# A change to a kernel

A Trainium2 kernel in Tile. Each change is traced through the code before it is run; then its result is given, and at the end why.

## The inputs

From the reference program:

~~~python
D_MODEL = 1024
BATCH = 1
SEQ = 1024
DEPTH = 1
DEC_BATCH = 8
DEC_SEQ = 4
PAST_LEN = 8192
PAGE_SIZE = 128
D_PLE = 256
MIX_A = 512
MIX_B = 512
N_HEADS_A = 4
HEAD_DIM_A = MIX_A // N_HEADS_A
CONV_W = 4
CHUNK_A = 64
S5_GROUP = 16
N_GROUPS_B = MIX_B // S5_GROUP
S5_STATE = 64
EPS = 1e-6
IN_COLS = 3 * MIX_A + 2 * N_HEADS_A + 2 * MIX_B
SPLIT_IDX = (MIX_A, 2 * MIX_A, 3 * MIX_A, 3 * MIX_A + N_HEADS_A,
             3 * MIX_A + 2 * N_HEADS_A, 3 * MIX_A + 2 * N_HEADS_A + MIX_B)
kernel_name = 'hymba_mlstm_s5_decode_step'
_first_inputs = setup_inputs
_narrow_inputs = setup_inputs
~~~

The reference program's inputs, by name, type and shape:

~~~text
x_prompt: float32 [1, 1024, 1024]
x_sample: float32 [8, 4, 1024]
p_prompt: float32 [1, 1, 1024, 256]
p_sample: float32 [1, 8, 4, 256]
state_mlstm_C: float32 [1, 8, 4, 128, 128]
state_mlstm_n: float32 [1, 8, 4, 128]
state_mlstm_m: float32 [1, 8, 4]
state_conv: float32 [1, 8, 3, 512]
state_s5_re: float32 [1, 8, 32, 64]
state_s5_im: float32 [1, 8, 32, 64]
ln_mix: float32 [1, 1024]
w_in: float32 [1, 1024, 2568]
b_igate: float32 [1, 4]
b_fgate: float32 [1, 4]
conv_w: float32 [1, 4, 512]
conv_b: float32 [1, 512]
w_q: float32 [1, 4, 128, 128]
w_k: float32 [1, 4, 128, 128]
w_v: float32 [1, 4, 128, 128]
ln_head: float32 [1, 512]
skip_a: float32 [1, 512]
s5_lam_re: float32 [1, 32, 64]
s5_lam_im: float32 [1, 32, 64]
s5_log_dt: float32 [1, 32, 64]
s5_B_re: float32 [1, 32, 64, 16]
s5_B_im: float32 [1, 32, 64, 16]
s5_C_re: float32 [1, 32, 16, 64]
s5_C_im: float32 [1, 32, 16, 64]
s5_D: float32 [1, 512]
w_glu: float32 [1, 512, 512]
b_glu: float32 [1, 512]
w_out: float32 [1, 1024, 1024]
w_ple: float32 [1, 256, 1024]
ln_ple: float32 [1, 1024]
w_ple_gate: float32 [1, 1024, 1024]
ln_final: float32 [1024]
~~~

## The kernel

This version passes the check below. Parts that the changes do not touch are left out, as marked.

~~~python
from contextlib import ExitStack
import concourse.bass as bass
import concourse.tile as tile
from concourse import mybir
from concourse.masks import make_identity
from concourse._compat import with_exitstack
F32 = mybir.dt.float32
F32R = mybir.dt.float32r
AF = mybir.ActivationFunctionType
ALU = mybir.AluOpType
MUL, ADD, SUB, MAX, MIN = ALU.mult, ALU.add, ALU.subtract, ALU.max, ALU.min
EPS = 1e-6
E1 = 2.718281828459045
PI_LO = 3.1415925
INV2PI = 0.15915494309189535
C2PI = (6.28125, 0.0019350051879882812, 3.01991598196e-07)
MAGIC = 12582912.0
GK = 0.7978845608028654
GC = 0.044715
NEG = -1.0e30
CH = ((0, 256), (256, 384), (640, 416))
FILL_A, FILL_B, FILL_C = 15500, 3600, 4400
LOC = tuple((c, 128 * (i - b)) for i, (c, b) in enumerate(((0, 0),) * 2 + ((1, 2),) * 3 + ((2, 5),) * 4))
@with_exitstack
def tile_hymba(ctx: ExitStack, tc: tile.TileContext, d: dict, o: list):
    nc = tc.nc
    (y_p, y_s, o_pC, o_pn, o_pm, o_pconv, o_pre, o_pim, o_sC, o_sn, o_sm, o_sconv, o_sre, o_sim) = o
    V, A, G, T = nc.vector, nc.scalar, nc.gpsimd, nc.tensor
    def dma(out, in_):
        nc.sync.dma_start(out, in_)
    def bcast(vec, n, parts=128):
        return bass.AP(tensor=vec.tensor, offset=vec.offset, ap=[[0, parts], [1, n]])
    const = ctx.enter_context(tc.tile_pool(name="const", bufs=1))
    dram = ctx.enter_context(tc.tile_pool(name="dram", bufs=1, space=bass.MemoryType.DRAM))
    ident = const.tile([128, 128], F32, name="ident")
    make_identity(nc, ident)
    mhalf = const.tile([128, 16], F32, name="mhalf")
    G.memset(mhalf, -0.5)
    ebase = const.tile([128, 32], F32, name="ebase")
    G.memset(ebase, E1)
    cols = const.tile([128, 112], F32, name="cols")
    def rsqrt(out, in_, scale, eps, tmp):
        n = in_.shape[-1]
        p = in_.shape[0]
        V.tensor_scalar(tmp, in_, scale, eps, op0=MUL, op1=ADD)
        G.tensor_tensor(out, tmp, mhalf[:p, :n], op=ALU.pow)
    d_z = dram.tile([8, 128, 1056], F32, name="d_z")
    d_m0 = [dram.tile([4, 128, 512], F32, name=f"d_m0{i}") for i in range(2)]
    d_m1 = dram.tile([4, 128, 256], F32, name="d_m1")
    psum1 = ctx.enter_context(ExitStack())
    psM = psum1.enter_context(tc.tile_pool(name="psM", bufs=2, space=bass.MemoryType.PSUM, reuse_waits="tile"))
    psT = psum1.enter_context(tc.tile_pool(name="psT", bufs=1, space=bass.MemoryType.PSUM, reuse_waits="tile"))
    psS = psum1.enter_context(tc.tile_pool(name="psS", bufs=2, space=bass.MemoryType.PSUM, reuse_waits="tile"))
    psN = psum1.enter_context(tc.tile_pool(name="psN", bufs=2, space=bass.MemoryType.PSUM, reuse_waits="tile"))
    psG = psum1.enter_context(tc.tile_pool(name="psG", bufs=1, space=bass.MemoryType.PSUM, reuse_waits="tile"))
    def pg(shape, name):
        return psG.tile(shape, F32, tag="gt", name=name)
    def pm(shape, name):
        return psM.tile(shape, F32, tag="mm", name=name)
    def pt(shape, name):
        return psT.tile(shape, F32, tag="tr", name=name)
    def pn(shape, name):
        return psN.tile(shape, F32, tag="nu", name=name)
    def pv(shape, name):
        return psS.tile(shape, F32, tag="sm", name=name)
    pA = ExitStack()
    pM = ExitStack()
    mlc = pM.enter_context(tc.tile_pool(name="mlc", bufs=1, side="right", reuse_waits="tile"))
    pxm = pM.enter_context(tc.tile_pool(name="pxm", bufs=1, side="right", reuse_waits="tile"))
    pw = pA.enter_context(tc.tile_pool(name="pw", bufs=1, reuse_waits="tile"))
    pa = pA.enter_context(tc.tile_pool(name="pa", bufs=1, reuse_waits="tile"))
    gpx = pA.enter_context(ExitStack())
    gp_ = gpx.enter_context(tc.tile_pool(name="gatep", bufs=1, reuse_waits="tile"))
    aTh = [pa.tile([128, 8, n], F32R, name=f"aTh{c}") for c, (_, n) in enumerate(CH)]
    aTl = [pa.tile([128, 8, n], F32R, name=f"aTl{c}") for c, (_, n) in enumerate(CH)]
    def wtile(src, kk, n, name, use=None):
        raw = pw.tile([128, kk, n], F32, tag="wraw", name=f"raw_{name}", bufs=2)
        if isinstance(src, list):
            off = 0
            for s in src:
                w = s.shape[-1]
                dma(raw[:, :, off:off + w], s)
                off += w
        else:
            dma(raw, src)
        if use is not None:
            use(raw)
        hi = pw.tile([128, kk, n], F32R, tag="whi", name=f"hi_{name}", bufs=3)
        lo = pw.tile([128, kk, n], F32R, tag="wlo", name=f"lo_{name}", bufs=3)
        with tc.high_priority():
            A.copy(hi, raw)
            lo_engine[0].tensor_tensor(lo, raw, hi.bitcast(F32), op=SUB)
        return hi, lo
    lo_engine = [G]
    def mm3(ps, wh, wl, xh, xl, first, last):
        T.matmul(ps, wh, xh, start=first, stop=False)
        T.matmul(ps, wh, xl, start=False, stop=False)
        T.matmul(ps, wl, xh, start=False, stop=last)
    w_in = d["w_in"][0]
    def wcols(c0, n, k0=0, k1=8):
        return w_in[k0 * 128:k1 * 128, c0:c0 + n].rearrange("(k p) m -> p k m", p=128)
    s5x = ExitStack()
    s5c = s5x.enter_context(tc.tile_pool(name="s5c", bufs=1, side="right", reuse_waits="tile"))
    xphase = ExitStack()
    xp = xphase.enter_context(tc.tile_pool(name="xp", bufs=1, side="right", reuse_waits="tile"))
    ln_row = xp.tile([128, 1024], F32, name="ln_row")
    def x_src(i):
        if i < 8:
            return d["x_prompt"][0, i * 128:(i + 1) * 128, :]
        return d["x_sample"].rearrange("b t e -> (b t) e")
    def x_load(i):
        xt = xp.tile([128, 1024], F32, tag="xt", name="xt", bufs=5)
        for q in range(1 if i else 2):
            w = 1024 if i else 512
            dma(xt[:128 if i < 8 else 32, w * q:w * q + w], x_src(i)[:, w * q:w * q + w])
        return xt
    def x_tile(i, xt):
        n = 128 if i < 8 else 32
        xn = xp.tile([128, 1024], F32, tag="xn", name="xn", bufs=4)
        ss = xp.tile([128, 1], F32, tag="ss", name="ss", bufs=3)
        rr = xp.tile([128, 2], F32, tag="rr", name="rr", bufs=3)
# ... lines 122 to 125 left out
        else:
            s2 = xp.tile([128, 2], F32, name="s2")
# ... lines 128 to 137 left out
        for q in range(2):
# ... lines 139 to 143 left out
            V.tensor_tensor(aTl[c][:, 4 * q:4 * q + 4, off:off + n], tp[:, :, :n], hi.bitcast(F32), op=SUB)
    def mtile_g(hi, lo, evac, name, cs=(0, 1, 2)):
        for c in cs:
            t0, n = CH[c]
            ps = pm([128, 416], f"ps_{name}")
            for k in range(8):
                mm3(ps[:, :n], hi[:, k, :], lo[:, k, :], aTh[c][:, k, :n], aTl[c][:, k, :n], k == 0, k == 7)
                if k < 7:
                    yield 3 * n
            with tc.high_priority():
                evac(c, t0, n, ps)
            yield 3 * n
    def mtile(hi, lo, evac, name, cs=(0, 1, 2)):
        for _ in mtile_g(hi, lo, evac, name, cs):
            pass
    NH = (264, 256)
    d_so = dram.tile([8, 128, 512], F32, name="d_so")
    mlc1 = mlc
    gates = mlc.tile([128, 8, 9], F32, name="gates")
    G.memset(gates, 0.0)
    bgr = mlc.tile([128, 8], F32, name="bgr")
    sos = mlc.tile([128, 128], F32, name="sos")
    def o_w(hh, kk, use=None):
        n = NH[hh]
        src = [wcols(1024 + 256 * hh, 256, 4 * kk, 4 * kk + 4)]
        if hh == 0:
            src.append(wcols(1536, 8, 4 * kk, 4 * kk + 4))
        return wtile(src, 4, n, f"o{hh}{kk}", use)
    def o_tile(hh, ws, i):
        for _ in o_tile_g(hh, ws, i):
            pass
    def o_tile_g(hh, ws, i):
        n = NH[hh]
        m = 128 if i < 8 else 32
        c, off = LOC[i]
        ps = pm([128, 264], "ps_o")
        for k in range(8):
            hi, lo = ws[k // 4]
            mm3(ps[:m, :n], aTh[c][:, k, off:off + m], aTl[c][:, k, off:off + m],
                hi[:, k % 4, :], lo[:, k % 4, :], k == 0, k == 7)
            if k < 7:
                yield 3 * n
        with tc.high_priority():
            if i < 8:
                sot = mlc1.tile([128, 256], F32, tag="sot", name="sot", bufs=2)
                A.activation(sot, ps[:, 0:256], AF.Tanh, scale=0.5)
                dma(d_so[i, :, 256 * hh:256 * hh + 256], sot)
            else:
                for h in range(2):
                    p0 = 32 * (2 * hh + h)
                    A.activation(sos[p0:p0 + 32, :], ps[:32, 128 * h:128 * h + 128], AF.Tanh, scale=0.5)
            if hh == 0:
                V.tensor_tensor(gates[:m, :, i], ps[:m, 256:264], bgr[:m], op=ADD)
        yield 3 * n
    def o_rest():
        aT8 = pw.tile([128, 8, 32], F32, tag="ztmp", name="aT8", bufs=2)
        V.tensor_tensor(aT8, aTh[2][:, :, 384:416].bitcast(F32), aTl[2][:, :, 384:416].bitcast(F32), op=ADD)
        ps = pm([128, 64], "po8")
        ws = []
        for kk in range(2):
            def use(raw):
                for k in range(4):
                    for j in range(4):
                        T.matmul(ps[32 * j:32 * j + 32], aT8[:, 4 * kk + k, :], raw[:, k, 64 * j:64 * j + 64],
                                 start=kk + k == 0, stop=4 * kk + k == 7)
            ws.append(o_w(1, kk, use))
        for j in range(4):
            p0 = 32 * (2 + j // 2)
            A.activation(sos[p0:p0 + 32, 64 * (j % 2):64 * (j % 2) + 64], ps[32 * j:32 * j + 32], AF.Tanh, scale=0.5)
        yield 1200
        for i in range(8):
            yield from o_tile_g(1, ws, i)
    def xs_w(j):
        return wtile(wcols(1544 + 128 * j, 128), 8, 128, f"xs{j}")
    d_us = [dram.tile([8, 16, 8, 144], F32, name=f"d_us{j}") for j in range(4)]
    xsj = {}
    def s5_x(j, c):
        for _ in s5_x_g(j, c):
            pass
    def s5_x_g(j, c):
        if c == 0:
            xs = s5c.tile([128, 8, 144], F32, tag="xs", name="xs", bufs=2)
# ... lines 226 to 228 left out
        xs = xsj[j]
        def evac(c, t0, n, ps):
            n8 = min(n, 1024 - t0)
            A.copy(xs[:, :, 8 + t0 // 8:8 + (t0 + n8) // 8], ps[:, :n8].rearrange("p (k s) -> p s k", s=8))
            if c == 2:
                v = ps[:, 384:416].rearrange("p (b t) -> p t b", t=4)
                A.copy(xs[:, 0:4, 0:8], v)
                A.copy(xs[:, 4:8, 136:144], v)
        yield from mtile_g(*xsw[j], evac, "xs", (c,))
# ... lines 238 to 259 left out
    rows = xp.tile([112, 128], F32, name="rows")
    for r0, src in (
        (0, d["s5_lam_re"][0].rearrange("(a b) p -> a (b p)", b=2)),
        (16, d["s5_lam_im"][0].rearrange("(a b) p -> a (b p)", b=2)),
        (32, d["s5_log_dt"][0].rearrange("(a b) p -> a (b p)", b=2)),
        (48, d["ln_head"][0].rearrange("(a b) -> a b", b=128)),
        (52, d["skip_a"][0].rearrange("(a b) -> a b", b=128)),
# ... lines 267 to 275 left out
    hcols = const.tile([128, 32], F32, name="hcols")
# ... lines 277 to 284 left out
    s5d = s5x.enter_context(tc.tile_pool(name="s5d", bufs=1, side="right", reuse_waits="tile"))
    s5t = ExitStack()
    s5p = s5t.enter_context(tc.tile_pool(name="s5p", bufs=1, side="right", reuse_waits="tile"))
    def st(n, name):
        return s5c.tile([128, n], F32, name=name)
# ... lines 290 to 307 left out
    A.activation(t1, rg, AF.Sin, scale=0.5)
    V.tensor_tensor(t1, t1, t1, op=MUL)
    V.tensor_scalar(er, t1, -2.0, 1.0, op0=MUL, op1=ADD)
    def normal(r, i):
        V.tensor_tensor(t1, r, r, op=MUL)
        V.tensor_tensor(t2, i, i, op=MUL)
        V.tensor_tensor(t1, t1, t2, op=ADD)
        V.tensor_scalar(t1, t1, -0.5, 1.5, op0=MUL, op1=ADD)
        V.tensor_tensor(r, r, t1, op=MUL)
        V.tensor_tensor(i, i, t1, op=MUL)
    def square(dr, di, r, i):
        V.tensor_tensor(t1, r, r, op=MUL)
        V.tensor_tensor(t2, i, i, op=MUL)
        V.tensor_tensor(dr, t1, t2, op=SUB)
        V.scalar_tensor_tensor(di, r, 2.0, i, op0=MUL, op1=MUL)
        normal(dr, di)
# ... lines 324 to 334 left out
    def cmul(eng, dr, di, ar, ai, br, bi, u1, u2):
        eng.tensor_tensor(u1, ar, br, op=MUL)
        eng.tensor_tensor(u2, ai, bi, op=MUL)
        eng.tensor_tensor(dr, u1, u2, op=SUB)
        eng.tensor_tensor(u1, ar, bi, op=MUL)
        eng.tensor_tensor(u2, ai, br, op=MUL)
        eng.tensor_tensor(di, u1, u2, op=ADD)
    pwr = s5c.tile([128, 16, 9], F32, name="pwr")
    pwi = s5c.tile([128, 16, 9], F32, name="pwi")
    cu1 = s5p.tile([128, 16, 8], F32, name="cu1")
    cu2 = s5p.tile([128, 16, 8], F32, name="cu2")
# ... lines 346 to 349 left out
    def bc(ap, n):
        return ap.unsqueeze(2).to_broadcast([128, ap.shape[1], n])
# ... lines 352 to 356 left out
    def base(l):
        return bas_r[:, 16 * l:16 * l + 16], bas_i[:, 16 * l:16 * l + 16]
    rAr, rAi = s5c.tile([128, 16, 8], F32, name="rAr"), s5c.tile([128, 16, 8], F32, name="rAi")
    rBr, rBi = s5c.tile([128, 16, 16], F32, name="rBr"), s5c.tile([128, 16, 16], F32, name="rBi")
# ... lines 361 to 385 left out
    Br = s5p.tile([128, 16, 16], F32, name="Br")
    Bi = s5p.tile([128, 16, 16], F32, name="Bi")
    for t_, s_ in ((Br, "s5_B_re"), (Bi, "s5_B_im")):
        dma(t_, d[s_][0].rearrange("(q g) p c -> (g p) q c", g=2))
    Bbr = s5p.tile([128, 16, 16], F32, name="Bbr")
    Bbi = s5p.tile([128, 16, 16], F32, name="Bbi")
    bu1 = s5p.tile([128, 16, 16], F32, name="bu1")
    bu2 = s5p.tile([128, 16, 16], F32, name="bu2")
    cmul(V, Bbr, Bbi, bc(gr, 16), bc(gi, 16), Br, Bi, bu1, bu2)
    Bs = s5c.tile([128, 33, 16], F32, name="Bs")
    V.memset(Bs[:, 32, :], 0.0)
    def stack(dst, re, im):
        for g2 in range(2):
            ph = slice(64 * g2, 64 * g2 + 64)
            A.copy(dst(slice(0, 64), g2), re[ph])
            A.copy(dst(slice(64, 128), g2), im[ph])
    stack(lambda ph, g2: Bs[ph, g2:32:2, :], Bbr, Bbi)
    Bj = s5d.tile([128, 32, 16], F32, name="Bj")
    pdr = s5d.tile([128, 32, 9], F32, name="pdr")
    pdi = s5d.tile([128, 32, 9], F32, name="pdi")
# ... lines 406 to 411 left out
    Cr = s5p.tile([128, 16, 16], F32, name="Cr")
    Ci = s5p.tile([128, 16, 16], F32, name="Ci")
    for t_, s_ in ((Cr, "s5_C_re"), (Ci, "s5_C_im")):
        for half in range(2):
            cn = s5p.tile([128, 2, 64], F32, tag="cn", name="cn", bufs=2)
# ... lines 417 to 421 left out
    Cs = s5d.tile([128, 32, 16], F32, name="Cs")
    Cj = s5d.tile([128, 32, 16], F32, name="Cj")
# ... lines 424 to 429 left out
    x0r = s5c.tile([128, 8, 16], F32, name="x0r")
    x0i = s5c.tile([128, 8, 16], F32, name="x0i")
    for t_, s_ in ((x0r, "state_s5_re"), (x0i, "state_s5_im")):
        sn_ = s5p.tile([128, 128], F32, tag="cn", name="sn_", bufs=2)
# ... lines 434 to 437 left out
    x0s = s5c.tile([128, 8, 32], F32, name="x0s")
    stack(lambda ph, g2: x0s[ph, :, g2:32:2], x0r, x0i)
    dsel = s5c.tile([128, 16], F32, name="dsel")
# ... lines 441 to 443 left out
    Dt = s5c.tile([128, 8], F32, name="Dt")
# ... lines 445 to 447 left out
    zt = s5p.tile([128, 512], F32, name="zt")
    V.memset(zt, 0.0)
    dK = dram.tile([8, 32, 4, 256], F32, name="dK")
    dma(dK[:, 0:16, :, 0:128].rearrange("u r i x -> u (r i) x"), zt)
    s5t.close()
    s5 = s5x.enter_context(tc.tile_pool(name="s5", bufs=1, side="right", reuse_waits="tile"))
    d_y = [dram.tile([16, 8, 4, 8, 32], F32, name=f"d_y{j}") for j in range(4)]
    d_ys = dram.tile([16, 32, 4, 8], F32, name="d_ys")
    ysm = s5c.tile([128, 32, 8], F32, name="ysm")
    fin = s5c.tile([128, 32], F32, name="fin")
    sfr = s5c.tile([128, 8, 16], F32, name="sfr")
    sfi = s5c.tile([128, 8, 16], F32, name="sfi")
    def table(dst, b1, b2, n, gs):
        def p4(t_):
            return t_[:, gs, 0:n].unsqueeze(3).to_broadcast([128, 4, n, 16])
        def b4(t_):
            return t_[:, gs].unsqueeze(2).to_broadcast([128, 4, n, 16])
        u1 = s5.tile([128, 4, 9, 16], F32, tag="u1", name="u1", bufs=1)
        u2 = s5.tile([128, 4, 9, 16], F32, tag="u2", name="u2", bufs=1)
        V.tensor_tensor(u1[:, :, :n], p4(pdr), b4(b1), op=MUL)
        V.tensor_tensor(u2[:, :, :n], p4(pdi), b4(b2), op=MUL)
        V.tensor_tensor(dst, u1[:, :, :n], u2[:, :, :n], op=ADD)
    def s5_in(u):
        wt = s5.tile([128, 4, 8, 16], F32, tag="wt", name="wt")
        table(wt, Bs, Bj, 8, slice(4 * u, 4 * u + 4))
        yield
        tp = pt([128, 4, 128], "tpW")
        for g in range(4):
            T.transpose(tp[:, g, :], wt[:, g].rearrange("p s c -> p (s c)"), ident)
        WV = s5.tile([128, 4, 128], F32, tag="WV", name="WV", bufs=1)
        A.copy(WV, tp)
        yield WV
    def s5_out(u):
        gs = slice(4 * u, 4 * u + 4)
        cs = s5.tile([128, 4, 9, 16], F32, tag="cs", name="cs", bufs=2)
# ... lines 483 to 489 left out
        ks = s5.tile([128, 128], F32, tag="ks", name="ks", bufs=1)
# ... lines 491 to 493 left out
        tz = pxm.tile([128, 4, 128], F32, tag="xm", name="tz", bufs=2)
        k0 = dK[u, 0:1, 0:1, 16:17]
        dma(tz, bass.AP(tensor=k0.tensor, offset=k0.offset, ap=[[16, 8], [256, 64], [1, 128]]))
        yield cs, tz
    def s5_rot(u):
        qs = slice(2 * u, 2 * u + 2)
        rtr = s5.tile([128, 2, 16, 8], F32, tag="rtr", name="rtr", bufs=2)
        rti = s5.tile([128, 2, 16, 8], F32, tag="rti", name="rti", bufs=2)
        u3 = s5.tile([128, 2, 16, 8], F32, tag="u3", name="u3")
        def fb(ap):
            return ap.unsqueeze(2).to_broadcast([128, 2, 16, 8])
        def cb(ap):
            return ap.unsqueeze(3).to_broadcast([128, 2, 16, 8])
# ... lines 507 to 511 left out
    def s5_run(u, WV, cs, tz, rtr, rti):
        q0 = 2 * u
        gb = 4 * (u % 2)
        us = s5.tile([128, 4, 144], F32, tag="us", name="us", bufs=2)
        dma(us, d_us[u // 2].rearrange("s c g n -> (s c) g n")[:, gb:gb + 4])
        y2 = s5.tile([128, 4, 128], F32, tag="y2", name="y2", bufs=1)
# ... lines 518 to 525 left out
        w = [s5.tile([128, 2, 128], F32, tag=f"w{i}", name=f"w{i}", bufs=1) for i in range(4)]
# ... lines 527 to 534 left out
        zr = s5.tile([128, 2, 128], F32, tag="zr", name="zr")
        zi = s5.tile([128, 2, 128], F32, tag="zi", name="zi")
# ... lines 537 to 540 left out
        xs_ = s5.tile([128, 4, 137], F32, tag="xs_", name="xs_", bufs=2)
        G.memset(xs_[:, :, 8], 0.0)
        A.copy(xs_[:, :, 0:8], x0s[:, :, 2 * q0:2 * q0 + 4].rearrange("p b g -> p g b"))
        v = [s5.tile([128, 2, 128], F32, tag=f"w{i}", name=f"v{i}", bufs=1) for i in range(4)]
# ... lines 545 to 564 left out
        for q, ps in enumerate(pys):
            sq = s5.tile([128, 2, 136], F32, tag="sq", name="sq", bufs=2)
# ... lines 567 to 576 left out
    def s5_final():
# ... lines 578 to 581 left out
        f1 = s5.tile([128, 8, 16], F32, tag="w0", name="f1")
        f2 = s5.tile([128, 8, 16], F32, tag="w1", name="f2")
# ... lines 584 to 589 left out
        for t_, dst, tag in ((sfr, o_sre, "w2"), (sfi, o_sim, "zr")):
            tp = pt([128, 128], "tpf")
            T.transpose(tp, t_.rearrange("p b q -> p (b q)"), ident)
            ob = s5.tile([128, 128], F32, tag=tag, name="ob", bufs=1)
# ... lines 594 to 598 left out
        ob = s5.tile([32, 128], F32, tag="w3", name="ob2")
# ... lines 600 to 603 left out
    def z_tile(c0, idx, name):
        for _ in z_tile_g(c0, idx, name):
            pass
    def z_tile_g(c0, idx, name, free=None):
        hi, lo = wtile(wcols(c0, 128), 8, 128, name)
        def evac(c, t0, n, ps):
            tz_ = pw.tile([128, 416], F32, tag="ztmp", name="ztmp", bufs=2)
            A.activation(tz_[:, :n], ps[:, :n], AF.Tanh, scale=0.5)
            if free is not None:
                zc = free.tile([128, 416], F32, tag="zc", name="zc", bufs=1)
                A.copy(zc[:, :n], ps[:, :n])
                ps = zc
            V.scalar_tensor_tensor(tz_[:, :n], tz_[:, :n], 1.0, ps[:, :n], op0=ADD, op1=MUL)
            dma(d_z[idx, :, t0:t0 + n], tz_[:, :n])
        yield from mtile_g(hi, lo, evac, name)
    SC = 128.0 ** -0.5
    colv = mlc.tile([128, 3, 32], F32, name="colv")
    scol = mlc.tile([96, 2, 4], F32, name="scol")
    senm = mlc.tile([128, 1], F32, name="senm")
    d_row = dram.tile([2, 4, 8, 128], F32, name="d_row")
    d_srow = dram.tile([3, 4, 32], F32, name="d_srow")
    cmask = mlc.tile([128, 128], F32, name="cmask")
    def gt_(shape, name):
        return gp_.tile(shape, F32, name=name)
    def gates_g():
# ... lines 629 to 649 left out
        rw = gp_.tile([32, 2, 128], F32, tag="rw", name="rw", bufs=1)
# ... lines 651 to 676 left out
        nM = gp_.tile([32, 2, 128], F32, tag="rw", name="nM", bufs=1)
# ... lines 678 to 684 left out
        A.activation(wl_, g_, AF.Exp, bias=nML)
        A.activation(en_, m_, AF.Exp, scale=-1.0)
# ... lines 687 to 707 left out
        def fl(ap):
            return ap.rearrange("p b t -> p (b t)")
# ... lines 710 to 733 left out
        for i in range(3):
            V.tensor_copy(scol[32 * i:32 * i + 32, 0, :], tp[:, 0, :])
            V.tensor_scalar(scol[32 * i:32 * i + 32, 1, :], tp[:, 1, :], SC, None, op0=MUL)
        dma(senm, d_srow[2].rearrange("h t -> (h t)").unsqueeze(1))
        yield
    def filler():
        yield from o_rest()
        for j in range(4):
            yield from z_tile_g(2056 + 128 * j, 4 + j, f"zs{j}", s5)
        for h in range(2):
            yield from z_tile_g(512 + 128 * h, h, f"zm{h}", s5)
    fill = filler()
    def take(cols):
        for n in fill:
            cols -= n
            if cols <= 0:
                break
    def prod(gen):
        with tc.high_priority():
            return next(gen)
    for j in range(1, 4):
# ... lines 755 to 757 left out
    wq = mlc.tile([128, 4, 128], F32, name="wq")
    wk = mlc.tile([128, 4, 128], F32, name="wk")
    wv = mlc.tile([128, 4, 128], F32, name="wv")
    for t_, nm in ((wq, "w_q"), (wk, "w_k"), (wv, "w_v")):
        dma(t_, d[nm][0].rearrange("h p e -> p h e"))
    Gm = mlc.tile([128, 4, 128], F32, name="Gm")
    scT = mlc.tile([128, 4, 24], F32, name="scT")
# ... lines 765 to 770 left out
    for h in range(4):
# ... lines 772 to 774 left out
        wT = pw.tile([128, 2, 128], F32, tag="wT", name="wT", bufs=1)
# ... lines 776 to 780 left out
    with tc.manual_schedule(engines={mybir.EngineType.PE}):
        gate = gates_g()
        ins = [s5_in(u) for u in range(8)]
        outs = [s5_out(u) for u in range(8)]
        prod(ins[0])
        WV = prod(ins[0])
# ... lines 787 to 791 left out
        for u in range(8):
# ... lines 793 to 800 left out
            if u < 7:
                WV = prod(ins[u + 1])
# ... lines 803 to 816 left out
    CG = ((0, 288), (256, 256), (512, 256), (768, 256))
    wg = []
    def glu_w():
        for k in range(0, 4, 2):
            raw = pw.tile([128, 2, 512], F32, tag="wraw", name="raw_g", bufs=2)
            dma(raw, d["w_glu"][0][128 * k:128 * k + 256, :].rearrange("(k p) m -> p k m", p=128))
            hi = pgw.tile([128, 2, 512], F32R, name=f"hi_g{k}")
            lo = pgw.tile([128, 2, 512], F32R, name=f"lo_g{k}")
            A.copy(hi, raw)
            G.tensor_tensor(lo, raw, hi.bitcast(F32), op=SUB)
            wg.extend((hi[:, i, :], lo[:, i, :]) for i in range(2))
    mX = []
    def glu():
        for c, (t0, n) in enumerate(CG):
            smp = n > 256
            yb = pxm.tile([128, 4, 8, 32], F32, tag="xm", name="yb", bufs=2)
            if smp:
                ysb = gl.tile([128, 4, 4, 8], F32, tag="ysb", name="ysb", bufs=1)
            for j in range(4):
                dma(yb[:, j].rearrange("p t n -> p (t n)"), d_y[j][:, :, c].rearrange("c g t n -> g c (t n)"))
                if smp:
                    dma(ysb[:, j].rearrange("p t b -> p (t b)"),
                        d_ys[:, 8 * j:8 * j + 8].rearrange("c g t b -> g c (t b)"))
            yf = yb.rearrange("p j t n -> p j (t n)")
            ys = [(0, 256, yf)]
            if smp:
                ys.append((256, 288, ysb.rearrange("p j t b -> p j (t b)")))
            yh = gl.tile([128, 4, 288], F32R, tag="yh", name="yh", bufs=2)
            yl = gl.tile([128, 4, 288], F32R, tag="yl", name="yl", bufs=2)
            for js in [slice(j, j + 1) for j in range(4)]:
                for a, b, v in ys:
                    h_ = yh[:, js, a:b]
                    A.activation(h_, v[:, js], AF.Copy, scale=0.5)
                    V.scalar_tensor_tensor(yl[:, js, a:b], v[:, js], 0.5, h_.bitcast(F32), op0=MUL, op1=SUB)
            zg = gl.tile([128, 4, 288], F32, tag="zg", name="zg", bufs=2)
            dma(zg[:, :, :256], d_z[4:8, :, t0:t0 + 256].rearrange("j p t -> p j t"))
            if smp:
                dma(zg[:, :, 256:288], d_z[4:8, :, 1024:1056].rearrange("j p t -> p j t"))
            for j in range(4):
                ps = pm([128, 288], "ps_g")
                for k in range(4):
                    hi, lo = wg[k]
                    mm3(ps[:, :n], hi[:, 128 * j:128 * j + 128], lo[:, 128 * j:128 * j + 128],
                        yh[:, k, :n], yl[:, k, :n], k == 0, k == 3)
                tg = gl.tile([128, 288], F32, tag="tg", name="tg", bufs=2)
                A.activation(tg[:, :n], ps[:, :n], AF.Tanh, scale=0.5, bias=bgl[:, j:j + 1])
                for a, b, v in ys:
                    V.scalar_tensor_tensor(tg[:, a:b], tg[:, a:b], 1.0, v[:, j], op0=ADD, op1=MUL)
                zv = zg[:, j, :256].rearrange("p (n t) -> p n t", t=8)
                G.tensor_tensor(zv, tg[:, :256].rearrange("p (t n) -> p n t", t=8), zv, op=MUL)
                if smp:
                    V.scalar_tensor_tensor(mt8[:, 4 + j].rearrange("p (b t) -> p b t", t=4),
                                           tg[:, 256:].rearrange("p (t b) -> p b t", t=4), 0.125,
                                           zg[:, j, 256:].rearrange("p (b t) -> p b t", t=4), op0=MUL, op1=MUL)
            if c == 3:
                dma(d_m1.rearrange("j p t -> p j t"), zg[:, :, :256])
            else:
                mh = pX.tile([128, 4, 256], F32R, tag="hTh", name=f"mXh{c}", bufs=3)
                mlo = pX.tile([128, 4, 256], F32R, tag="hTl", name=f"mXl{c}", bufs=3)
                A.activation(mh, zg[:, :, :256], AF.Copy, scale=0.125)
                V.scalar_tensor_tensor(mlo, zg[:, :, :256], 0.125, mh.bitcast(F32), op0=MUL, op1=SUB)
                mX.append((mh, mlo))
    gpx.close()
    mx = ExitStack()
    mg = pM.enter_context(ExitStack())
    mo = pM.enter_context(tc.tile_pool(name="mo", bufs=1, side="right", reuse_waits="tile"))
    pgw = mg.enter_context(tc.tile_pool(name="pgw", bufs=1, side="right", reuse_waits="tile"))
    ml = mx.enter_context(tc.tile_pool(name="ml", bufs=1, side="right", reuse_waits="tile"))
    xsm = mlc.tile([128, 4, 8, 7], F32, name="xsm")
    mt8 = mo.tile([128, 8, 32], F32, name="mt8")
    xcs = mlc.tile([128, 4, 32], F32, name="xcs")
    pcn = mlc.tile([128, 4, 27], F32, name="pcn")
    pnc = mlc.tile([128, 4], F32, name="pnc")
    def mtile_xm(h):
        hi, lo = wtile(wcols(128 * h, 128), 8, 128, f"xm{h}")
        xm = pxm.tile([128, 1027], F32, tag="xm", name="xm", bufs=2)
        V.memset(xm[:, 0:3], 0.0)
        def evac(c, t0, n, ps):
            n8 = min(n, 1024 - t0)
            A.copy(xm[:, 3 + t0:3 + t0 + n8], ps[:, :n8])
            if c == 2:
                A.copy(xsm[:, h, :, 3:7], ps[:, 384:416].rearrange("p (b t) -> p b t", t=4))
        V.tensor_copy(xsm[:, h, :, 0:3], scT[:, h, :].rearrange("p (b j) -> p b j", j=3))
        mtile(hi, lo, evac, "xm")
        V.tensor_copy(pcn[:, h, 0:24].rearrange("p (b j) -> p b j", j=3), xsm[:, h, :, 4:7])
        V.tensor_copy(pcn[:, h, 24:27], xm[:, 1024:1027])
        xc = ml.tile([128, 1024], F32, tag="xc", name="xc", bufs=2)
        A.activation(xc, xm[:, 0:1024], AF.Identity, bias=cvb[:, h:h + 1], scale=cvw[:, h:h + 1])
        for j in range(1, 4):
            V.scalar_tensor_tensor(xc, xm[:, j:j + 1024], cvw[:, 4 * j + h:4 * j + h + 1], xc, op0=MUL, op1=ADD)
        for q in range(2):
            tt_ = ml.tile([128, 512], F32, tag="sk", name="ctmp", bufs=2)
            A.activation(tt_, xc[:, 512 * q:512 * q + 512], AF.Tanh)
            V.scalar_tensor_tensor(xc[:, 512 * q:512 * q + 512], tt_, 1.0, xc[:, 512 * q:512 * q + 512],
                                   op0=ADD, op1=MUL)
        a_ = ml.tile([128, 2, 8, 4], F32, tag="csm", name="csm", bufs=1)
        A.activation(a_[:, 0], xsm[:, h, :, 0:4], AF.Identity, bias=cvb[:, h:h + 1], scale=cvw[:, h:h + 1])
        for j in range(1, 4):
            V.scalar_tensor_tensor(a_[:, 0], xsm[:, h, :, j:j + 4], cvw[:, 4 * j + h:4 * j + h + 1], a_[:, 0],
                                   op0=MUL, op1=ADD)
        A.activation(a_[:, 1], a_[:, 0], AF.Tanh)
        V.scalar_tensor_tensor(xcs[:, h, :].rearrange("p (b t) -> p b t", t=4), a_[:, 1], 1.0, a_[:, 0],
                               op0=ADD, op1=MUL)
        v1 = ml.tile([128, 8, 129], F32, tag="v1", name="v1", bufs=2)
        V.memset(v1[:, :, 128:129], 1.0)
        for t in range(2):
            ps = pv([128, 4, 128], "vps")
            for c in range(4):
                cc = 4 * t + c
                T.matmul(ps[:, c, :], xm[:, 3 + 128 * cc:131 + 128 * cc], wv[:, h, :], start=True, stop=True)
            A.copy(v1[:, 4 * t:4 * t + 4, 0:128], ps)
        return v1, xc
    def mlstm(h, v1, xc):
        Cst = None
        for t in range(2):
            sl = slice(512 * t, 512 * t + 512)
            gc = 8 * h + 4 * t
            nmb = mo.tile([128, 4, 128], F32, tag="nmb", name="nmb", bufs=2)
            dcb = mo.tile([128, 4, 128], F32, tag="dcb", name="dcb", bufs=2)
# ... lines 936 to 938 left out
            qp = mo.tile([128, 512], F32, tag="qp", name="qp", bufs=2)
# ... lines 940 to 942 left out
            xw = mo.tile([128, 4, 128], F32, tag="xw", name="xw", bufs=2)
# ... lines 944 to 957 left out
            qd = ml.tile([128, 4, 128], F32, tag="qd", name="qd", bufs=2)
            G.tensor_tensor(qd, qp.rearrange("p (c x) -> p c x", x=128), dcb, op=MUL)
            so4 = mo.tile([128, 4, 128], F32, tag="so4", name="so4", bufs=2)
            hs = so4
            dma(so4, d_so[4 * t:4 * t + 4, :, 128 * h:128 * h + 128].rearrange("c p v -> p c v"))
            qn = ml.tile([128, 4], F32, tag="qn", name="qn", bufs=2)
            for c in range(4):
# ... lines 965 to 969 left out
                Cn = ml.tile([128, 129], F32, tag="Cst", name="Cst", bufs=3)
# ... lines 971 to 981 left out
            sk = ml.tile([128, 512], F32, tag="sk", name="sk", bufs=2)
            A.mul(sk, xc[:, sl], skp[:, h:h + 1])
            V.scalar_tensor_tensor(sk, tp.rearrange("p c x -> p (c x)"), lnh[:, h:h + 1], sk, op0=MUL, op1=ADD)
            zt = mo.tile([128, 512], F32, tag="zt", name="zt", bufs=2)
# ... lines 986 to 990 left out
        fo = ml.tile([128, 129], F32, tag="Cst", name="fo", bufs=3)
# ... lines 992 to 994 left out
    def lnorm(hs, qn, enm, p, n):
        w_ = [ml.tile([128, n], F32, tag=f"ln{i}", name=f"ln{i}", bufs=2) for i in range(5)]
# ... lines 997 to 999 left out
        st_ = ml.tile([128, n, 6], F32, tag="bst", name="bst", bufs=2)
        mv = ml.tile([128, n, 2], F32, tag="bmv", name="bmv", bufs=2)
# ... lines 1002 to 1012 left out
    xmc = {}
    def zs_tile(j):
        z_tile(2056 + 128 * j, 4 + j, f"zs{j}")
    def zm_tile(h):
        z_tile(512 + 128 * h, h, f"zm{h}")
    def sample_head(h):
# ... lines 1019 to 1021 left out
        qT = ml.tile([128, 32], F32, tag="sqT", name="sqT")
        kT = ml.tile([128, 32], F32, tag="skT", name="skT")
# ... lines 1024 to 1026 left out
        xv = ml.tile([128, 2, 3, 32], F32, tag="sxv", name="sxv")
# ... lines 1028 to 1032 left out
        v1 = ml.tile([32, 129], F32, tag="sv1", name="sv1")
        V.memset(v1[:, 128:129], 1.0)
        A.copy(v1[:, 0:128], kv[0:32, 1, :])
        kw3 = ml.tile([96, 128], F32R, tag="skw3", name="skw3")
        v3 = ml.tile([96, 129], F32R, tag="sv3", name="sv3")
# ... lines 1038 to 1045 left out
        T.matmul(sps, kT, qT, start=True, stop=True)
        sd = ml.tile([32, 32], F32, tag="ssd", name="ssd")
        V.tensor_tensor(sd, smb[:, h, :], sps, op=MUL)
        qm = ml.tile([128, 8, 36], F32, tag="sqm", name="sqm")
# ... lines 1050 to 1052 left out
        c0 = ml.tile([128, 8, 129], F32, tag="sc0", name="sc0", bufs=1)
# ... lines 1054 to 1061 left out
        np4 = ml.tile([128, 129], F32, tag="skw", name="snp4")
        A.copy(np4, nps)
        fs = pg([32, 129], "sfold")
        T.matmul(fs, fold, np4, start=True, stop=True)
        A.copy(shs[32 * h:32 * h + 32, 0, :], fs)
        dl = sdc[:, h, :].rearrange("p (b t) -> p b t", t=4)[:, :, 3:4]
        for b0, nb in ((0, 2), (2, 2), (4, 2), (6, 2)):
            ups = pg([128, 2, 129], "sups")
            vm = ml.tile([96, 2, 129], F32R, tag="svm", name="svm", bufs=1)
# ... lines 1071 to 1078 left out
    def sample_end():
        tp = pg([32, 128], "tpn")
        T.transpose(tp, snc.rearrange("p b h -> p (b h)"), ident)
        ob = ml.tile([32, 128], F32, tag="skw", name="sob", bufs=1)
        A.copy(ob, tp)
        dma(o_sn[0].rearrange("b h k -> (b h) k"), ob)
        hs = shs[:, :, 0:128]
        V.scalar_tensor_tensor(hs[:, 0, :], sos, 1.0, hs[:, 0, :], op0=ADD, op1=MUL)
        lnorm(hs, shs[:, 0, 128:129], senm, 128, 1)
        tp = pg([128, 4, 32], "tpsh")
        T.transpose(tp.rearrange("p h t -> p (h t)"), hs[:, 0, :], ident)
        zt = ml.tile([128, 4, 32], F32, tag="szt", name="szt")
        dma(zt, d_z[0:4, :, 1024:1056].rearrange("h p t -> p h t"))
        sk = ml.tile([128, 4, 32], F32, tag="ssk", name="ssk")
        for h in range(4):
            G.tensor_scalar(sk[:, h, :], xcs[:, h, :], skp[:, h:h + 1], None, op0=MUL)
            V.scalar_tensor_tensor(sk[:, h, :], tp[:, h, :], lnh[:, h:h + 1], sk[:, h, :], op0=MUL, op1=ADD)
        G.tensor_tensor(mt8[:, 0:4, :], sk, zt, op=MUL)
    def prompt_end():
        tp = pt([4, 128], "tpn")
        T.transpose(tp, pnc, ident)
        ob = ml.tile([32, 128], F32, tag="skw", name="pob", bufs=1)
        A.copy(ob[:4], tp)
        dma(o_pn[0, 0], ob[:4])
        tp = pt([27, 4, 128], "tpcv")
        for h in range(4):
            T.transpose(tp[:, h, :], pcn[:, h, :], ident)
        ob = ml.tile([27, 512], F32, tag="sc0", name="cob", bufs=1)
        A.copy(ob, tp.rearrange("p h e -> p (h e)"))
        dma(o_sconv[0].rearrange("b j e -> (b j) e"), ob[0:24])
        dma(o_pconv[0, 0], ob[24:27])
    def wload(src, k, q, nm, use=None):
        raw = pW.tile([128, 512], F32, tag="Wraw", name="Wraw", bufs=4)
        dma(raw, src[128 * k:128 * k + 128, 512 * q:512 * q + 512])
        pool = pW1 if q else pW
        hi = pool.tile([128, 512], F32R, tag="Whi", name=f"{nm}h{k}", bufs=8)
        lo = pool.tile([128, 512], F32R, tag="Wlo", name=f"{nm}l{k}", bufs=8)
        A.copy(hi, raw)
        if use is not None:
            use(raw, k, q)
        (G if k % 2 else V).tensor_tensor(lo, raw, hi.bitcast(F32), op=SUB)
        return hi, lo
    KO = (4, 5, 6, 7, 0, 1, 2, 3)
    def sample_mm(ps, x, w, k, q, first, last):
        for i in range(4):
            T.matmul(ps[32 * i:32 * i + 32, q, :], x[:, k, :], w[:, 128 * i:128 * i + 128], start=first, stop=last)
    ps8s = []
    def out_use(raw, k, q):
        if not ps8s:
            ps8s.append(pg([128, 2, 128], "po8"))
        sample_mm(ps8s[0], mt8, raw, k, q, k == 4, k == 3)
    Wo = {}
    def wo_load(q):
        for k in KO:
            Wo[k, q] = wload(d["w_out"][0], k, q, "wo", out_use)
    def mlstm_first(h):
        with tc.high_priority():
            mlstm(h, *xmc[h])
    bmask = mlc.tile([96, 8], F32, name="bmask")
    G.memset(bmask, 1.0)
    smask = mlc.tile([32, 4, 32], F32, name="smask")
# ... lines 1140 to 1150 left out
    smb = mlc.tile([32, 4, 32], F32, name="smb")
    dma(smb, d_srow[0].unsqueeze(0).to_broadcast([32, 4, 32]))
    sdc = mlc.tile([128, 4, 32], F32, name="sdc")
# ... lines 1154 to 1157 left out
    shs = ml.tile([128, 1, 129], F32, name="shs")
    fold = ml.tile([128, 32], F32, name="fold")
    V.reduce_sum(fold, ident.rearrange("p (g t) -> p t g", g=4), axis=mybir.AxisListType.X)
    snc = mlc.tile([128, 8, 4], F32, name="snc")
    xmc[0] = mtile_xm(0)
    xmc[1] = mtile_xm(1)
# ... lines 1164 to 1167 left out
    glu_w()
    mlstm(0, *xmc[0])
    mlstm_first(1)
    xmc[2] = mtile_xm(2)
    sample_head(2)
    xmc[3] = mtile_xm(3)
    with tc.high_priority():
        sample_head(3)
    zm_tile(3)
    zm_tile(2)
    mlstm_first(2)
    sample_end()
    pA.close()
    ph2 = ctx.enter_context(ExitStack())
    pX = ph2.enter_context(tc.tile_pool(name="pX", bufs=1, reuse_waits="tile"))
    pW = ph2.enter_context(tc.tile_pool(name="pW", bufs=1, reuse_waits="tile"))
    glx = ExitStack()
    gl = glx.enter_context(tc.tile_pool(name="gl", bufs=1, reuse_waits="tile"))
    glu()
    mlstm(3, *xmc[3])
# ... lines 1188 to 1190 left out
    glx.close()
    mg.close()
    pW1 = ph2.enter_context(tc.tile_pool(name="pW1", bufs=1, reuse_waits="tile"))
    pH = ph2.enter_context(tc.tile_pool(name="pH", bufs=1, reuse_waits="tile"))
    d_h = dram.tile([1024, 1024], F32, name="d_h")
    hTh, hTl = [], []
    h8 = pH.tile([32, 1024], F32, name="h8")
    hT8 = pH.tile([128, 8, 32], F32, name="hT8")
    wo_load(1)
    def out_tile(i):
        t0 = 128 * i
        xt = pxm.tile([128, 1024], F32, tag="xm", name="xt2", bufs=2)
        dma(xt, x_src(i))
        for l, x in ((hTh, "h"), (hTl, "l")):
            if i < 5:
                l.append(pH.tile([128, 8, 128], F32R, name=f"hT{x}{i}"))
            else:
                l.append(pX.tile([128, 8, 128], F32R, tag=f"hT{x}", name=f"hT{x}{i}", bufs=3))
        parts = []
        for x in ((0, 1) if i > 5 else (0,)):
            mt, mh, mlo = (mo.tile([128, 4, 128], dt_, tag=tg_, name=nm, bufs=2) for tg_, nm, dt_ in zip(
# ... lines 1212 to 1243 left out
    def out_sample():
        dma(h8, x_src(8))
        hs = pxm.tile([32, 1024], F32, tag="xm", name="hs8", bufs=2)
        for q in range(2):
            for i in range(4):
                A.copy(hs[:, 512 * q + 128 * i:512 * q + 128 * i + 128], ps8s[0][32 * i:32 * i + 32, q, :])
        V.tensor_tensor(h8, h8, hs, op=ADD)
        tp = pn([128, 8, 32], "tr8")
        for k in range(8):
            T.transpose(tp[:, k, :], h8[:, 128 * k:128 * k + 128], ident[:32, :32])
        A.copy(hT8, tp)
    def pair(fn, i):
        fs = [fn(i), fn(i + 1)]
        for q in range(2):
            for f in fs:
                f(q)
# ... lines 1260 to 1263 left out
    pP = ph2.enter_context(tc.tile_pool(name="pP", bufs=1, reuse_waits="tile"))
    Wp = {}
    for q in range(2):
        for k in range(2):
            raw = pW.tile([128, 512], F32, tag="Wraw", name="Wraw", bufs=4)
            dma(raw, d["w_ple"][0][128 * k:128 * k + 128, 512 * q:512 * q + 512])
            hi = pP.tile([128, 512], F32R, name=f"wph{k}{q}")
            lo = pP.tile([128, 512], F32R, name=f"wpl{k}{q}")
# ... lines 1272 to 1275 left out
    pG = ph2.enter_context(tc.tile_pool(name="pG", bufs=1, side="right", reuse_waits="tile"))
    lnp = pG.tile([128, 1024], F32, name="lnp")
# ... lines 1278 to 1280 left out
    def gate_sample(raw, k, q):
        sample_mm(psg, hT8, raw, k, q, k == 4, k == 3)
    Wg = {(k, q): wload(d["w_ple_gate"][0], k, q, "wg", gate_sample) for q in range(2) for k in KO}
    lnf = pG.tile([128, 1024], F32, name="lnf")
    dma(lnf, bcast(d["ln_final"], 1024))
    def gate_tile(i):
        n = 128 if i < 8 else 32
        t0 = 128 * i
        p_t = pG.tile([128, 256], F32, tag="p_t", name="p_t", bufs=2)
        dma(p_t[:n], d["p_prompt"][0, 0, t0:t0 + n, :] if i < 8 else d["p_sample"][0].rearrange("b t e -> (b t) e"))
        if i < 8:
            h_t = pG.tile([128, 1024], F32, tag="h_t", name="h_t", bufs=2)
# ... lines 1293 to 1298 left out
        ph = pG.tile([128, 2, 128], F32R, tag="ph", name="ph", bufs=2)
        pl = pG.tile([128, 2, 128], F32R, tag="pl", name="pl", bufs=2)
        A.copy(ph[:, :, :n], tp[:, :, :n])
        V.tensor_tensor(pl[:, :, :n], tp[:, :, :n], ph[:, :, :n].bitcast(F32), op=SUB)
        e_t = pG.tile([128, 1024], F32, tag="e_t", name="e_t", bufs=2)
        g_t = pG.tile([128, 1024], F32, tag="g_t", name="g_t", bufs=2)
        sc = pG.tile([128, 8], F32, tag="sc", name="sc", bufs=3)
# ... lines 1306 to 1370 left out
_INS = ['x_prompt', 'x_sample', 'p_prompt', 'p_sample', 'state_mlstm_C', 'state_mlstm_n', 'state_mlstm_m',
# ... lines 1372 to 1374 left out
_OUTS = [(1, 1024, 1024), (8, 4, 1024), (1, 1, 4, 128, 128), (1, 1, 4, 128), (1, 1, 4), (1, 1, 3, 512),
         (1, 1, 32, 64), (1, 1, 32, 64), (1, 8, 4, 128, 128), (1, 8, 4, 128), (1, 8, 4), (1, 8, 3, 512),
         (1, 8, 32, 64), (1, 8, 32, 64)]
def kernel(**inputs):
# ... lines 1379 to 1385 left out
    for name in _INS:
        a = _np.ascontiguousarray(inputs[name])
        arrays[f"in_{name}"] = a
        args[name] = nc.dram_tensor(f"in_{name}", a.shape, _mybir.dt.from_np(a.dtype), kind="ExternalInput").ap()
    for i, shape in enumerate(_OUTS):
        outs.append(nc.dram_tensor(f"out_{i}", shape, _mybir.dt.float32, kind="ExternalOutput").ap())
# ... lines 1392 to 1396 left out
~~~

## The check

Each version is built for the chip and then run in the instruction-level simulator with its race detector on. The run must end, and the outputs must be finite and agree with the reference within bounds. A version can fail by a data race, a semaphore race, a deadlock, NaN or inf, wrong values, a read of memory that it has not written, or a refusal by the build. The simulator fills memory that was never written with NaN and refuses most reads of bytes that still belong to an earlier tile. Tile gives a tile its slot at its first write; tiles of one tag take their slots in the order in which the code first writes them, while other ready work may be reordered; a deadlock over slots is found when the kernel is built.

## Change 1, to the kernel above

~~~diff
--- before.py
+++ after.py
@@ -19,7 +19,7 @@
 GC = 0.044715
 NEG = -1.0e30
 CH = ((0, 256), (256, 384), (640, 416))
-FILL_A, FILL_B, FILL_C = 15500, 3600, 4400
+FILL_A, FILL_B, FILL_C = 16500, 3600, 4400
 LOC = tuple((c, 128 * (i - b)) for i, (c, b) in enumerate(((0, 0),) * 2 + ((1, 2),) * 3 + ((2, 5),) * 4))
 @with_exitstack
 def tile_hymba(ctx: ExitStack, tc: tile.TileContext, d: dict, o: list):
@@ -73,7 +73,7 @@
     gp_ = gpx.enter_context(tc.tile_pool(name="gatep", bufs=1, reuse_waits="tile"))
     aTh = [pa.tile([128, 8, n], F32R, name=f"aTh{c}") for c, (_, n) in enumerate(CH)]
     aTl = [pa.tile([128, 8, n], F32R, name=f"aTl{c}") for c, (_, n) in enumerate(CH)]
-    def wtile(src, kk, n, name, use=None):
+    def wtile(src, kk, n, name, use=None, own=None):
         raw = pw.tile([128, kk, n], F32, tag="wraw", name=f"raw_{name}", bufs=2)
         if isinstance(src, list):
             off = 0
@@ -85,17 +85,21 @@
             dma(raw, src)
         if use is not None:
             use(raw)
-        hi = pw.tile([128, kk, n], F32R, tag="whi", name=f"hi_{name}", bufs=3)
-        lo = pw.tile([128, kk, n], F32R, tag="wlo", name=f"lo_{name}", bufs=3)
+        if own is None:
+            hi = pw.tile([128, kk, n], F32R, tag="whi", name=f"hi_{name}", bufs=2)
+            lo = pw.tile([128, kk, n], F32R, tag="wlo", name=f"lo_{name}", bufs=2)
+        else:
+            hi, lo = (own.tile([128, kk, n], F32R, name=f"{x}_{name}") for x in ("hi", "lo"))
         with tc.high_priority():
             A.copy(hi, raw)
             lo_engine[0].tensor_tensor(lo, raw, hi.bitcast(F32), op=SUB)
         return hi, lo
     lo_engine = [G]
+    last_mm = [None]
     def mm3(ps, wh, wl, xh, xl, first, last):
         T.matmul(ps, wh, xh, start=first, stop=False)
         T.matmul(ps, wh, xl, start=False, stop=False)
-        T.matmul(ps, wl, xh, start=False, stop=last)
+        last_mm[0] = T.matmul(ps, wl, xh, start=False, stop=last).ins
     w_in = d["w_in"][0]
     def wcols(c0, n, k0=0, k1=8):
         return w_in[k0 * 128:k1 * 128, c0:c0 + n].rearrange("(k p) m -> p k m", p=128)
@@ -168,7 +172,7 @@
         src = [wcols(1024 + 256 * hh, 256, 4 * kk, 4 * kk + 4)]
         if hh == 0:
             src.append(wcols(1536, 8, 4 * kk, 4 * kk + 4))
-        return wtile(src, 4, n, f"o{hh}{kk}", use)
+        return wtile(src, 4, n, f"o{hh}{kk}", use, None if hh else xp)
     def o_tile(hh, ws, i):
         for _ in o_tile_g(hh, ws, i):
             pass
@@ -610,7 +614,7 @@
             tz_ = pw.tile([128, 416], F32, tag="ztmp", name="ztmp", bufs=2)
             A.activation(tz_[:, :n], ps[:, :n], AF.Tanh, scale=0.5)
             if free is not None:
-                zc = free.tile([128, 416], F32, tag="zc", name="zc", bufs=1)
+                zc = free.tile([128, 416], F32, tag="zc", name="zc", bufs=2)
                 A.copy(zc[:, :n], ps[:, :n])
                 ps = zc
             V.scalar_tensor_tensor(tz_[:, :n], tz_[:, :n], 1.0, ps[:, :n], op0=ADD, op1=MUL)
@@ -736,12 +740,24 @@
             V.tensor_scalar(scol[32 * i:32 * i + 32, 1, :], tp[:, 1, :], SC, None, op0=MUL)
         dma(senm, d_srow[2].rearrange("h t -> (h t)").unsqueeze(1))
         yield
+    xsm = mlc.tile([128, 4, 8, 7], F32, name="xsm")
+    d_xm = dram.tile([2, 128, 1024], F32, name="d_xm")
+    def xm_g(h):
+        hi, lo = wtile(wcols(128 * h, 128), 8, 128, f"xm{h}")
+        def evac(c, t0, n, ps):
+            n8 = min(n, 1024 - t0)
+            xe = pw.tile([128, 416], F32, tag="ztmp", name="xe", bufs=2)
+            A.copy(xe[:, :n8], ps[:, :n8])
+            dma(d_xm[h, :, t0:t0 + n8], xe[:, :n8])
+            if c == 2:
+                A.copy(xsm[:, h, :, 3:7], ps[:, 384:416].rearrange("p (b t) -> p b t", t=4))
+        yield from mtile_g(hi, lo, evac, "xm")
     def filler():
         yield from o_rest()
-        for j in range(4):
-            yield from z_tile_g(2056 + 128 * j, 4 + j, f"zs{j}", s5)
+        for h in range(4):
+            yield from z_tile_g(512 + 128 * h, h, f"zm{h}", s5)
         for h in range(2):
-            yield from z_tile_g(512 + 128 * h, h, f"zm{h}", s5)
+            yield from xm_g(h)
     fill = filler()
     def take(cols):
         for n in fill:
@@ -825,9 +841,10 @@
             A.copy(hi, raw)
             G.tensor_tensor(lo, raw, hi.bitcast(F32), op=SUB)
             wg.extend((hi[:, i, :], lo[:, i, :]) for i in range(2))
-    mX = []
+    mX = {}
     def glu():
-        for c, (t0, n) in enumerate(CG):
+        for c in (1, 0, 2, 3):
+            t0, n = CG[c]
             smp = n > 256
             yb = pxm.tile([128, 4, 8, 32], F32, tag="xm", name="yb", bufs=2)
             if smp:
@@ -841,8 +858,8 @@
             ys = [(0, 256, yf)]
             if smp:
                 ys.append((256, 288, ysb.rearrange("p j t b -> p j (t b)")))
-            yh = gl.tile([128, 4, 288], F32R, tag="yh", name="yh", bufs=2)
-            yl = gl.tile([128, 4, 288], F32R, tag="yl", name="yl", bufs=2)
+            yh, yl = ((gl1 if c == 1 else gl).tile([128, 4, 256 if c == 1 else 288], F32R, tag=t, name=t, bufs=1 if c == 1 else 2)
+                      for t in ("yh", "yl"))
             for js in [slice(j, j + 1) for j in range(4)]:
                 for a, b, v in ys:
                     h_ = yh[:, js, a:b]
@@ -875,29 +892,33 @@
                 mlo = pX.tile([128, 4, 256], F32R, tag="hTl", name=f"mXl{c}", bufs=3)
                 A.activation(mh, zg[:, :, :256], AF.Copy, scale=0.125)
                 V.scalar_tensor_tensor(mlo, zg[:, :, :256], 0.125, mh.bitcast(F32), op0=MUL, op1=SUB)
-                mX.append((mh, mlo))
+                mX[c] = (mh, mlo)
     gpx.close()
     mx = ExitStack()
     mg = pM.enter_context(ExitStack())
     mo = pM.enter_context(tc.tile_pool(name="mo", bufs=1, side="right", reuse_waits="tile"))
     pgw = mg.enter_context(tc.tile_pool(name="pgw", bufs=1, side="right", reuse_waits="tile"))
+    gl1 = mg.enter_context(tc.tile_pool(name="gl1", bufs=1, side="right", reuse_waits="tile"))
     ml = mx.enter_context(tc.tile_pool(name="ml", bufs=1, side="right", reuse_waits="tile"))
-    xsm = mlc.tile([128, 4, 8, 7], F32, name="xsm")
     mt8 = mo.tile([128, 8, 32], F32, name="mt8")
     xcs = mlc.tile([128, 4, 32], F32, name="xcs")
     pcn = mlc.tile([128, 4, 27], F32, name="pcn")
     pnc = mlc.tile([128, 4], F32, name="pnc")
     def mtile_xm(h):
-        hi, lo = wtile(wcols(128 * h, 128), 8, 128, f"xm{h}")
         xm = pxm.tile([128, 1027], F32, tag="xm", name="xm", bufs=2)
         V.memset(xm[:, 0:3], 0.0)
+        if h < 2:
+            dma(xm[:, 3:], d_xm[h])
+        else:
+            hi, lo = wtile(wcols(128 * h, 128), 8, 128, f"xm{h}")
         def evac(c, t0, n, ps):
             n8 = min(n, 1024 - t0)
             A.copy(xm[:, 3 + t0:3 + t0 + n8], ps[:, :n8])
             if c == 2:
                 A.copy(xsm[:, h, :, 3:7], ps[:, 384:416].rearrange("p (b t) -> p b t", t=4))
         V.tensor_copy(xsm[:, h, :, 0:3], scT[:, h, :].rearrange("p (b j) -> p b j", j=3))
-        mtile(hi, lo, evac, "xm")
+        if h > 1:
+            mtile(hi, lo, evac, "xm")
         V.tensor_copy(pcn[:, h, 0:24].rearrange("p (b j) -> p b j", j=3), xsm[:, h, :, 4:7])
         V.tensor_copy(pcn[:, h, 24:27], xm[:, 1024:1027])
         xc = ml.tile([128, 1024], F32, tag="xc", name="xc", bufs=2)
@@ -1171,12 +1192,15 @@
     xmc[2] = mtile_xm(2)
     sample_head(2)
     xmc[3] = mtile_xm(3)
+    xm_end = last_mm[0]
     with tc.high_priority():
         sample_head(3)
-    zm_tile(3)
-    zm_tile(2)
-    mlstm_first(2)
+    mlstm(2, *xmc[2])
+    mlstm(3, *xmc[3])
     sample_end()
+    with tc.issue_after(xm_end):
+        for j in range(4):
+            zs_tile(j)
     pA.close()
     ph2 = ctx.enter_context(ExitStack())
     pX = ph2.enter_context(tc.tile_pool(name="pX", bufs=1, reuse_waits="tile"))
@@ -1184,7 +1208,6 @@
     glx = ExitStack()
     gl = glx.enter_context(tc.tile_pool(name="gl", bufs=1, reuse_waits="tile"))
     glu()
-    mlstm(3, *xmc[3])
     prompt_end()
     mx.close()
     wo_load(0)
~~~

### Trace

1. Hunks in order.
   - `FILL_A` goes from 15500 to 16500: the column budget of a `take`.
   - `wtile` gains `own`. Tags `whi`/`wlo` in `pw` go from 3 slots to 2, and with `own` the pair comes from another pool under its own names.
   - `mm3` stores its last matmul in `last_mm`.
   - `o_w(0, ..)` passes `xp` as `own`.
   - `zc` in `s5` goes from 1 slot to 2.
   - `xsm` is created earlier in `mlc`. `d_xm` [2,128,1024] and `xm_g` are new.
   - The filler runs zm0..3 and xm0..1 in place of zs0..3 and zm0..1.
   - `mX` becomes a dict. `glu` visits c = 1, 0, 2, 3, and `yh`/`yl` of c = 1 come from the new pool `gl1`.
   - `mtile_xm(0/1)` loads from `d_xm`.
   - `mlstm(3)` moves before `pA.close()`. zm2/zm3 leave the tail and zs0..3 enter it under `tc.issue_after(xm_end)`.

2. Can two `whi` slots starve the first phase? Three pairs could be live there: o00, o01 and one xs pair, since `o_tile_g` reads `ws[k // 4]` for both halves. With `None if hh else xp`, o00 and o01 take tiles named `hi_o00`, `lo_o00`, `hi_o01` and `lo_o01` in `xp`. These are four separate tags, just as `hi_g0` and `hi_g2` are separate in `pgw`. Only xs pairs then use `pw`. The xs calls for j = 1..3 are left out, and the printed lines show no third pair.

3. Do two slots suffice in the filler, where PE order is the code's order? `o_rest` fills both (o10, o11) and holds them through i = 7. zm0's `A.copy(hi, raw)` waits for the last `ws[0]` reader (k = 3, i = 7), which PE issues before zm0's first matmul. zm1 takes the other slot, zm2 takes zm0's, and so on to xm1. Every wait points at earlier PE work, so there is no cycle. The `wraw` count of 2 is unchanged.

4. Filler totals. `o_rest` yields 1200 + 8·8·3·256 = 50352 and each of the six mtiles yields 8·3·1056 = 25344. That makes 202416 both before and after, because six tiles replace six. The larger `FILL_A` only moves work earlier. The `take` calls and any drain are in left-out lines. `take` breaks out of a `for` over a held generator, which leaves the generator usable.

5. Who writes `d_xm`, and in full? `xm_g` has chunks t0 = 0 (n8 256), 256 (n8 384) and 640 (n8 = min(416, 384) = 384), so columns 0..1023 of h = 0 and 1 are covered. Each chunk goes PSUM → `A.copy` → `xe` → DMA, so no DMA touches PSUM. `xe` shares tag `ztmp` (2 slots, 1664 B) with `aT8` and the z tiles, all of which are released by a later DMA or matmul. `dma(xm[:, 3:], d_xm[h])` has 1024 columns on both sides, and its 12-byte offset is a multiple of the 4-byte element. The Trainium skill (DMA page) says queue order does not order a read after an earlier write. Here `d_xm` is a pool tile, so the dependency is tracked and a semaphore wait is generated.

6. `xsm` for h = 0, 1: columns 3:7 are written by `xm_g` at c == 2, and columns 0:3 by `V.tensor_copy(... scT ...)` inside `mtile_xm`. Both precede the read `xsm[:, h, :, 4:7]` and the sample convolution. `mlc` stays open throughout. The old `xsm` line is deleted, so no second tile shadows the first.

7. `xm` itself: the memset covers 0:3 and the DMA covers 3:1027. Readers are `pcn`, `xc` and the `wv` matmuls, all inside `mtile_xm`. Tag `xm` has two slots, so xm2 waits for xm0's readers, which do not depend on xm2. For h < 2, `hi` is unset but `mtile` is guarded by `if h > 1`.

8. d_z: rows 0..3 are read by `mlstm`'s `zt` and by `sample_end`; all four now come from the filler, ahead of both. Rows 4..7 are read by `glu`, and `zs_tile(0..3)` stands before `glu()`. `z_tile` passes `free=None`, so the STT has one PSUM input (`ps`) and one SBUF input (`tz_`). The Trainium skill (PSUM page) allows at most one PSUM tensor input for VectorE, so this is legal. The closed `s5` pool is not touched.

9. Does `issue_after(xm_end)` make a cycle? `xm_end` is read after `mtile_xm(3)`, so it is that tile's final `mm3` matmul. The `wv` matmuls bypass `mm3`. The zs matmuls point back to it, and nothing before `xm_end` needs zs. On `whi`, zs0 takes xm2's slot and zs1 takes xm3's. Both are free once `xm_end` is done.

10. `mlstm(2)` and `mlstm(3)` before `pA.close()`: `xc` and `v1` have 2 slots. xc2 waits for `mlstm(0)` and xc3 for `mlstm(1)`, both earlier in code. xc2 and xc3 are live together until these two calls, and no xc4 exists. `pnc` is complete before `prompt_end`. `mlstm` is partly left out; its printed tiles use `mo` and `ml`, both open.

11. `glu` in order 1, 0, 2, 3. For c = 1, n = 256 and `ys` has only (0, 256), so `yh` [128,4,256] is wide enough. For c = 0, `ysb`, the 288-wide `yh` and the `mt8` write stay together, and `mt8` is complete before `wo_load(0)`. Tags `hTh`/`hTl` (3 slots) take c = 1, 0, 2. hT5 may inherit mX0's slot, whose readers are tiles 0 and 1, and hT7 may inherit mX2's, read by tiles 4 and 5. No printed line makes such a wait circular. The dict keeps integer indexing; the index site is left out.

12. Pool nesting: `mo`, `pgw`, `gl1`, `ml` open on the right. `mx.close()` drops `ml`, then `mg.close()` drops `gl1` and `pgw`. The order is last-in first-out.

13. Space, mlstm phase: `pw` loses 2·4224 = 8448 B and `gl1` adds 2·4096 = 8192 B, for a net of −256. Glu phase, left side: pX 24576 + pW 40960 + gl 30464 = 96000. With `gl1` that is 104192, below the old pA of 105728 against the same right side.

14. Space, first phase: `xp` gains 4·4224 = 16896 B and `pw` loses 8448. Visible `xp` is 4096 + 20480 + 16384 + about 560 + 16896 ≈ 58416; with `pw` at 29696 this gives 88112. The old `s5` phase had s5 39968 + s5d 8448 + pw 38144 = 86560. The new phase may exceed that by about 1.5 KB. The other pools (`pa` 67584, `pxm` 8216, `mlc` near 16.3 KB, `s5c` near 21 KB, const near 1.5 KB) bring it near 203 KB plus `gatep`. The limit is about 208 KiB. `gatep` is mostly left out, so the total cannot be closed, though nothing printed exceeds the limit. In the `s5` phase −8448 + 1664 is a saving.

15. Weighing: data flow, slot order and operands close at every printed line. The riskiest new access is the load of `xm[:, 3:]` from `d_xm`, closed by `dma(d_xm[h, :, t0:t0 + n8], xe[:, :n8])` covering all 1024 columns of a tracked tile. The remaining risks are the `xp` space total and left-out holders of `whi`. The forecast is a pass.

Verdict before the run: it passes the check (chance of passing: 77 in 100).

### Result

The version passed the check. It also gave the right result on a Trainium2 chip.

## Why change 1 passed

A near version deadlocked:

~~~text
DeadlockException: Deadlock detected!
Tile xs_1186 (needed by I-1187, InstMemset from kernel.py::227) is waiting for a slot of tag 'xs' (without tag= or offset=, a tile's tag is its name) of pool 's5c' (bufs=2); all of that tag's slots are held by xs_1089, xs_266.
Tile raw_xs2_1180 (needed by I-1181, InstDMACopy from kernel.py::30) is waiting for a slot of tag 'wraw' of pool 'pw' (bufs=2); all of that tag's slots are held by raw_xs0_148, raw_xs1_1083.
Tile hi_xs0_150 (needed by I-152, InstTensorCopy from kernel.py::91) is waiting for a slot of tag 'whi' of pool 'pw' (bufs=2); all of that tag's slots are held by hi_o00_133, hi_o01_142.
[cut]
~~~

From that version to this one:

~~~diff
--- before.py
+++ after.py
@@ -74,5 +74,5 @@
     aTh = [pa.tile([128, 8, n], F32R, name=f"aTh{c}") for c, (_, n) in enumerate(CH)]
     aTl = [pa.tile([128, 8, n], F32R, name=f"aTl{c}") for c, (_, n) in enumerate(CH)]
-    def wtile(src, kk, n, name, use=None):
+    def wtile(src, kk, n, name, use=None, own=None):
         raw = pw.tile([128, kk, n], F32, tag="wraw", name=f"raw_{name}", bufs=2)
         if isinstance(src, list):
@@ -86,6 +86,9 @@
         if use is not None:
             use(raw)
-        hi = pw.tile([128, kk, n], F32R, tag="whi", name=f"hi_{name}", bufs=2)
-        lo = pw.tile([128, kk, n], F32R, tag="wlo", name=f"lo_{name}", bufs=2)
+        if own is None:
+            hi = pw.tile([128, kk, n], F32R, tag="whi", name=f"hi_{name}", bufs=2)
+            lo = pw.tile([128, kk, n], F32R, tag="wlo", name=f"lo_{name}", bufs=2)
+        else:
+            hi, lo = (own.tile([128, kk, n], F32R, name=f"{x}_{name}") for x in ("hi", "lo"))
         with tc.high_priority():
             A.copy(hi, raw)
@@ -170,5 +173,5 @@
         if hh == 0:
             src.append(wcols(1536, 8, 4 * kk, 4 * kk + 4))
-        return wtile(src, 4, n, f"o{hh}{kk}", use)
+        return wtile(src, 4, n, f"o{hh}{kk}", use, None if hh else xp)
     def o_tile(hh, ws, i):
         for _ in o_tile_g(hh, ws, i):
~~~

The easiest place to break is the cut of tags `whi` and `wlo` in `pw` from three slots to two. `o_tile_g` reads `hi, lo = ws[k // 4]` with k from 0 to 7, so the pairs of o00 and o01 must both live until the last tile that uses them.

In the near version those pairs took both slots. Its message says `hi_xs0_150` waits for tag `whi`, "all of that tag's slots are held by hi_o00_133, hi_o01_142". Behind it `raw_xs2_1180` waits for `wraw`, held by the raws of xs0 and xs1, and `xs_1186` waits for tag `xs`. The rest of the cycle is cut; likely later `o_tile(0, ..)` work stands behind the blocked xs work.

Three lines remove this: `None if hh else xp` passes a pool, the `own` branch makes the pairs there, and `name=f"{x}_{name}"` without a tag gives each of the four tiles a slot of its own. The xs pairs then have both `pw` slots. In the kernel before the change `bufs=3` left one slot for xs0. The rule, from the message and from code: pairs of one tag alive together must not use up its slots while another is needed to free them. Later, `o_rest` again holds two, but nothing printed between its start and its last tile needs a third.

The trace in hindsight. Step 2 decided it: without a pool of their own, "Three pairs could be live there". It matches the near version's holders.

Step 13 is false at "`pw` loses 2·4224 = 8448 B": with o00 and o01 gone, the largest `whi`/`wlo` tile is 4096 B, so six slots of 4224 B become four of 4096 B, a loss of 8960 B and a net of −768. Step 14 is false at "`pw` loses 8448 B", "`pw` at 29696" and "−8448 + 1664": the values are 8960, 29184 and −8960 + 1664, so the first-phase sum is about 87600 and the excess over 86560 is about 1.0 KB, not "about 1.5 KB".

Steps 2, 4, 10, 11 and 14 leaned on left-out lines. The pass settles the space doubt and that no further `whi` holder blocks the build.

To carry over. When a rotating tag loses slots, count the tiles of that tag that must live together, including pairs held across a long loop, and check that those moved out get tags of their own in a pool that is open.
